# A change to a kernel

A Trainium2 kernel in Tile. Each change is traced through the code before it is run; then its result is given, and at the end why.

## The inputs

From the reference program:

~~~python
D_MODEL = 1024
BATCH = 1
SEQ = 512
DEPTH = 1
CTX_LEN = 256
GRID_W = 64
D_FOURIER = D_MODEL // 2
FOURIER_GROUPS = 4
FOURIER_GROUP_DIM = D_FOURIER // FOURIER_GROUPS
D_REC = D_MODEL - D_FOURIER
REC_HEADS = 4
REC_HEAD_DIM = D_REC // REC_HEADS
CHUNK = 64
SUB_CHUNK = 16
N_EXPERTS = 16
EC_CAPACITY_FACTOR = 2
D_EXPERT = 2816
NORM_EPS = 1e-6
D_IN = D_FOURIER + 5 * D_REC
N_ADA = 6
kernel_name = "hybrid_fnet_hgrn2_ec_moe_dit"
_drawn_inputs = setup_inputs
def setup_inputs(seed: int = 0) -> dict:
    key = jax.random.key(seed)
    ks = jax.random.split(key, 20)
    nrm = lambda k, shape, s: jax.random.normal(k, shape, jnp.float32) * s
    D = D_MODEL
    return {
        "x": nrm(ks[0], (BATCH, SEQ, D), 1.0),
        "c": nrm(ks[1], (BATCH, D), 1.0),
        "ctx": nrm(ks[2], (BATCH, CTX_LEN, D), 1.0),
        "c_ctx": nrm(ks[3], (D,), 1.0),
        "w_ada": nrm(ks[4], (DEPTH, D, N_ADA * D), 0.5 * D ** -0.5),
        "b_ada": nrm(ks[5], (DEPTH, N_ADA * D), 0.01),
        "g_mix": 1.0 + nrm(ks[6], (DEPTH, D), 0.02),
        "w_in": nrm(ks[7], (DEPTH, D, D_IN), D ** -0.5),
        "w_fourier": nrm(ks[8], (DEPTH, FOURIER_GROUPS, FOURIER_GROUP_DIM, FOURIER_GROUP_DIM), FOURIER_GROUP_DIM ** -0.5),
        "lb_logits": nrm(ks[9], (DEPTH + 1, 2, D_REC), 0.5),
        "g_rec": 1.0 + nrm(ks[10], (DEPTH, D_REC), 0.02),
        "w_out": nrm(ks[11], (DEPTH, D, D), D ** -0.5),
        "g_ffn": 1.0 + nrm(ks[12], (DEPTH, D), 0.02),
        "w_router": nrm(ks[13], (DEPTH, D, N_EXPERTS), D ** -0.5),
        "w_exp_gate": nrm(ks[14], (DEPTH, N_EXPERTS, D, D_EXPERT), D ** -0.5),
        "w_exp_up": nrm(ks[15], (DEPTH, N_EXPERTS, D, D_EXPERT), D ** -0.5),
        "w_exp_down": nrm(ks[16], (DEPTH, N_EXPERTS, D_EXPERT, D), D_EXPERT ** -0.5),
        "g_final": 1.0 + nrm(ks[17], (D,), 0.02),
    }
def setup_inputs(seed=0):
    import zlib
    import numpy as np
    out = dict(_drawn_inputs(seed))
    spreads = {}
    factors = {'ctx': 8.0,
     'c_ctx': 8.0,
     'b_ada': 5.599,
     'g_mix': 8.0,
     'lb_logits': 8.0,
     'g_rec': 8.0,
     'g_ffn': 8.0,
     'g_final': 2.871}
    for name, (base, spread) in spreads.items():
        noise = np.random.default_rng([zlib.crc32(name.encode()), seed]).standard_normal(out[name].shape)
        drawn = base * np.exp(spread * noise) if base else spread * noise
        out[name] = __import__('jax').numpy.asarray(drawn.astype(out[name].dtype))
    for name, factor in factors.items():
        out[name] = (out[name] * factor).astype(out[name].dtype)
    return out
~~~

## The kernel

This version passes the check below. Parts that the changes do not touch are left out, as marked.

~~~python
from contextlib import ExitStack
import numpy as np
import concourse.bass as bass
from concourse import mybir
from concourse._compat import with_exitstack
from concourse.masks import make_identity
F32 = mybir.dt.float32
F32R = mybir.dt.float32r
BF16 = mybir.dt.bfloat16
I32 = mybir.dt.int32
AF = mybir.ActivationFunctionType
ALU = mybir.AluOpType
AX = mybir.AxisListType
PSUM = bass.MemoryType.PSUM
P = 128
S = 512
CT = 256
D = 1024
NK = D // P
NH = 4
NE = 16
CAP = 64
DE = 2816
HALF = DE // 2
EPS = 1e-6
# ... lines 26 to 34 stand in the diff
C_GFFN = 72
C_GREC = 80
C_LB = 84
C_WR = 100
C_WF = 228
C_SMALL = 740
# ... lines 41 to 46 left out
NPOS = S // 2 + 1
NEV = S // 4 + 1
def raw(ap, offset, dims):
    return bass.AP(ap.tensor, ap.offset + offset, [list(ap.ap[0])] + [list(d) for d in dims])
@with_exitstack
def hybrid_kernel(ctx: ExitStack, tc, x, ctxt, small, const, pos, w_ada, b_ada, w_in, w_out,
                  wg, wu, wd, g_final, out):
# ... lines 54 to 59 stand in the diff
    def bank(tag, name):
        return ps.tile([P, 512], F32, tag=tag, bufs=NB[tag], name=name)
    pz = ctx.enter_context(tc.tile_pool(name="pz", bufs=1, side="left"))
    pk = tc.alloc_tile_pool(name="pk", bufs=1, side="left")
    p1b = tc.alloc_tile_pool(name="p1b", bufs=1, side="left")
    wst = tc.alloc_tile_pool(name="wst", bufs=1, side="right")
    hl = tc.alloc_tile_pool(name="hl", bufs=1, side="right")
    pc = tc.alloc_tile_pool(name="pc", bufs=1, side="left")
    sm = pz.tile([P, C_SMALL], F32, name="sm")
    ns.dma_start(sm, small)
    cst = pz.tile([P, K_ALL], F32, name="cst")
    ns.dma_start(cst, const)
    ident = pz.tile([P, P], F32, name="ident")
# ... lines 73 to 79 left out
    one = ones[:, 0:1]
# ... lines 81 to 85 left out
    RB, SB = 4, 4
    def raw_tile(name):
        return wst.tile([P, 2, 512], F32, tag="raw", bufs=RB, name=name)
# ... lines 89 to 93 left out
    def split_tile(w, name, low=None):
        wh = wst.tile([P, 2, 512], F32R, tag="wh", bufs=SB, name=f"{name}h")
        wl = wst.tile([P, 2, 512], F32R, tag="wl", bufs=SB, name=f"{name}l")
        ns.copy(wh, w)
        (low or nv).tensor_tensor(wl, w, wh.bitcast(F32), op=ALU.subtract)
        return wh, wl
    def mm3(o, a, b, start, stop):
        nt.matmul(o, lhsT=a[0], rhs=b[0], start=start, stop=False)
        nt.matmul(o, lhsT=a[1], rhs=b[0], start=False, stop=False)
        nt.matmul(o, lhsT=a[0], rhs=b[1], start=False, stop=stop)
    def pick(pair, sl):
        return (pair[0][sl], pair[1][sl])
# ... lines 106 to 119 left out
    def ada_first(hf):
        acc = bank("z", f"adaA{hf}")
        hs = slice(hf * 4, hf * 4 + 4)
        for k in range(NK):
            w = wst.tile([P, 2, 512], F32, tag="wh" if k % 2 else "wl", bufs=SB, name=f"adaw{hf}_{k}")
# ... lines 125 to 130 left out
        tp = bank("m", f"adaT{hf}")
        for i in range(2):
            nt.transpose(tp[:, i * P:(i + 1) * P], row[:, i * P:(i + 1) * P], ident)
        src = raw(tp[:], 0, [[1, 2], [32, 4], [P, 2]])
# ... lines 135 to 144 left out
    fq = p1b.tile([P, NH, 3, S], F32, tag="fq", name="xT_")
# ... lines 146 to 148 left out
    def norm_rows(i, rows):
        junk = p1b.tile([P, D], F32, tag="gg", name=f"junk{i}")
        ns.activation(junk, rows, AF.Square, accum_out=ssq[:, i:i + 1])
        rms_scale(rr[:, i:i + 1], ssq[:, i:i + 1], 1, D)
        nv.tensor_scalar(rows, rows, rr[:, i:i + 1], None, op0=ALU.mult)
    for i in range(4):
        norm_rows(i, xlat[:, i, :])
    for k in range(NK):
        tp = bank("acc", f"xTp{k}")
        for i in range(4):
            nt.transpose(tp[:, i * P:(i + 1) * P], xlat[:, i, k * P:(k + 1) * P], ident)
        if k % 2:
# ... lines 161 to 173 stand in the diff
    lbt = pz.tile([P, 2, 8], F32, name="lbt")
    lbm = pz.tile([P, 8], F32, name="lbm")
    nv.tensor_tensor(lbm, lbl[:, 0, :], lbl[:, 1, :], op=ALU.max)
    nv.tensor_tensor(lbt, lbl, lbm[:, None, :].to_broadcast([P, 2, 8]), op=ALU.subtract)
    ns.activation(lbt, lbt, AF.Exp)
    nv.tensor_tensor(lbm, lbt[:, 0, :], lbt[:, 1, :], op=ALU.add)
    nv.reciprocal(lbm, lbm)
    nv.tensor_tensor(lb.rearrange("p a h -> p (a h)"), lbt[:, 0, :], lbm, op=ALU.mult)
    nv.tensor_scalar(omlb, lb, -1.0, 1.0, op0=ALU.mult, op1=ALU.add)
    class Segment:
        def __init__(self, name, col, rows, with_ctx, low=None):
# ... lines 185 to 209 stand in the diff
                        mm3(self.ac[i], pick(hctx, (ALL, k, slice(i * P, (i + 1) * P))), w, st, sp)
                        yield
                elif self.with_ctx:
                    for i in range(4):
                        cb = slice(i * P, (i + 1) * P)
                        mm3(self.ac[i // 2][:, (i % 2) * CT:(i % 2 + 1) * CT],
                            pick(w, (ALL, cb)), pick(hctx, (ALL, k)),
                            st and i % 2 == 0, sp and i % 2 == 1)
                        if i % 2:
                            yield
        def step(self, kk):
            for _ in self.units(kk):
                pass
    class AdaGroup:
# ... lines 224 to 234 left out
        def finish(self):
# ... lines 236 to 242 left out
            nv.tensor_tensor(row, self.acc, brow, op=ALU.add)
            tp = bank("m", f"adagT{g}")
            for i in range(4):
                nt.transpose(tp[:, i * P:(i + 1) * P], row[:, i * P:(i + 1) * P], ident)
            return row, raw(tp[:], 0, [[32, 4], [P, 4]])
    sq = Segment("q", 512, False, False)
    sff = Segment("ff", 1536, False, True)
    sfb = Segment("fb", 2048, False, True)
    sv = Segment("v", 1024, True, True)
    sg = Segment("g", 2560, False, False, ng)
    su = Segment("u", 0, False, False, ng)
    ada_first(0)
# ... lines 255 to 261 stand in the diff
    sq.load(2)
    sq.load(3)
# ... lines 264 to 270 stand in the diff
        norm_rows(4 + i, xctx[:, i, :])
    for k in range(0, NK, 2):
        tp = bank("c", f"xTc{k}")
        for a in range(2):
            for i in range(2):
                nt.transpose(tp[:, (2 * a + i) * P:(2 * a + i + 1) * P],
                             xctx[:, i, (k + a) * P:(k + a + 1) * P], ident)
# ... lines 278 to 284 stand in the diff
        nv.tensor_tensor(fq[:, i, 2, :], sq.al[i], fq[:, i, 2, :], op=ALU.mult)
    v_lat = [p1b.tile([P, 512], F32, name=f"v{i}") for i in range(4)]
    s0 = p1b.tile([P, 2, NH, P], F32, name="s0")
    v_ctx = [pc.tile([P, 512], F32, name=f"vc{i}") for i in range(2)]
    fctx = [pc.tile([P, NH, CT], F32, name=f"fctx{d}") for d in range(2)]
    def gates_ctx(d, seg):
        for b in range(2):
            hs = slice(2 * b, 2 * b + 2)
            ns.activation(fctx[d][:, hs, :], seg.ac[b].rearrange("p (h n) -> p h n", h=2), AF.Sigmoid)
            for i in (2 * b, 2 * b + 1):
                nv.tensor_scalar(fctx[d][:, i, :], fctx[d][:, i, :], omlb[:, d, i:i + 1],
                                 lb[:, d, i:i + 1], op0=ALU.mult, op1=ALU.add)
# ... lines 297 to 302 left out
    def ctx_states(d):
# ... lines 304 to 314 left out
        for b in range(2):
            tp = bank("m", f"kcT{d}_{b}")
# ... lines 317 to 331 left out
    adabuf = (pk.tile([P, 4, D], F32, tag="rows", name="adabuf0"),
              p1b.tile([P, 2, D], F32, tag="gg", name="adabuf1"))
    ag1, ag2 = AdaGroup(1), AdaGroup(2)
    for kk in range(4):
# ... lines 336 to 342 left out
    gt1b = pk.tile([P, D], F32, tag="gt1", name="gt1b")
# ... lines 344 to 346 left out
    for j in range(2):
        src = arow1[32 * j:32 * j + 1, :]
        ns.dma_start(gt1b[:, j * 512:(j + 1) * 512],
                     bass.AP(src.tensor, src.offset, [list(src.ap[0]), [0, P], [1, 512]]))
    for kk in range(4):
        sff.step(kk)
        ag2.step(2 * kk)
        ag2.step(2 * kk + 1)
    gates_ctx(0, sff)
    for i in range(NH):
        gates_lat(0, sff, i)
    arow2, atp = ag2.finish()
    a2 = pz.tile([P, NK], F32, name="a2")
    nv.scalar_tensor_tensor(a2.rearrange("p (j i) -> p j i", j=2), atp[:, 0:2, :], 1.0,
                            sm[:, C_GFFN:C_GFFN + 8].rearrange("p (j i) -> p j i", j=2),
                            op0=ALU.add, op1=ALU.mult)
    for j in range(2):
# ... lines 364 to 370 stand in the diff
        for n, _ in enumerate(sfb.units(kk)):
            if kk > 0 and n % 8 == 4:
                next(cst0, None)
    for _ in cst0:
        pass
    for i in range(2):
        gates_lat(1, sfb, i)
    gates_ctx(1, sfb)
    for i in range(2, NH):
        gates_lat(1, sfb, i)
# ... lines 381 to 428 stand in the diff
            b = bank("c", f"sc{h}_{l}")
            for c in range(4):
                for qd in range(4):
                    t0 = c * P + qd * 32
# ... lines 433 to 439 stand in the diff
                nv.copy_predicated(dg, mask[:, l][:, None, :].to_broadcast([P, 4, 32]), sc)
        B = 1
        l = 1
# ... lines 443 to 488 stand in the diff
        st = ph.tile([P, 2, 3, P], F32, tag="st", name=f"st{h}")
        order = ((0, 1, 2), (3, 2, 1))
        kts = []
        for d in range(2):
            tp = bank("mz"[d], f"ktp{h}_{d}")
            for i, c in enumerate(order[d]):
                nt.transpose(tp[:, i * P:(i + 1) * P], X[:, 3 * d, c * P:(c + 1) * P], ident)
# ... lines 496 to 501 stand in the diff
            for i, c in enumerate(order[d]):
                nt.matmul(dp[:, i * P:(i + 1) * P], lhsT=kts[d][:, i, :], rhs=v_lat[c][:, hc],
                          start=True, stop=True)
            for i, c in enumerate(order[d]):
# ... lines 506 to 513 stand in the diff
            sf = s0[:, 0, h, :] if c == 0 else st[:, 0, c - 1, :]
            sb = s0[:, 1, h, :] if c == 3 else st[:, 1, 2 - c, :]
# ... lines 516 to 656 stand in the diff
    aff = pz.tile([P, 4, NE], F32, name="aff")
    posm = pz.tile([P, 4, NE], F32, name="posm")
    rr2 = pz.tile([P, 4], F32, name="rr2")
    ss2 = pz.tile([P, 4], F32, name="ss2")
    mx = pz.tile([P, 4], F32, name="mx")
# ... lines 662 to 665 left out
    ng.memset(tri[:, 1, :], 1.0)
    pq = tc.alloc_tile_pool(name="pq", bufs=1, side="right")
    sh2r = pq.tile([P, NK, P], F32, tag="x2t", bufs=2, name="sh2r")
    ng.tensor_copy(sh2r, sh2[:, :, None].to_broadcast([P, NK, P]))
    cand = [pq.tile([NE, (CAP if i else 0) + P], F32, name=f"cand{i}") for i in range(4)]
    junk2 = pq.tile([P, D], F32, name="junk2")
    ssh = pq.tile([P, 4, 2], F32, name="ssh")
    x2ts = {}
# ... lines 674 to 680 stand in the diff
        nv.tensor_tensor(acc_x[:, i, hs], oacc[i][hf], acc_x[:, i, hs], op=ALU.add)
        ns.activation(junk2[:, hs], acc_x[:, i, hs], AF.Square, accum_out=ssh[:, i, hf:hf + 1])
        yield
    def turn_rows(i, hf):
        if hf == 0:
            x2ts[i] = pq.tile([P, NK, P], F32, tag="x2t", bufs=2, name=f"x2t{i}")
        tp = bank("acc" if i < 3 else "c", f"x2tp{i}_{hf}")
        for a in range(4):
            k = 4 * hf + a
            nt.transpose(tp[:, a * P:(a + 1) * P], acc_x[:, i, k * P:(k + 1) * P], ident)
        (nv.tensor_copy if hf and i == 3 else ns.copy)(x2ts[i][:, 4 * hf:4 * hf + 4].rearrange("p a n -> p (a n)"), tp)
# ... lines 692 to 694 left out
        nv.tensor_scalar(r, r, EPS, None, op0=ALU.add)
# ... lines 696 to 703 left out
        ns.activation(af, af, AF.Exp, bias=mx[:, i:i + 1], accum_out=sme[:, i:i + 1])
        nv.reciprocal(sme[:, i:i + 1], sme[:, i:i + 1])
        nv.tensor_scalar(af, af, sme[:, i:i + 1], None, op0=ALU.mult)
    def aff_rows(i):
        tp = bank("acc", f"affT{i}")
# ... lines 709 to 730 left out
        for hf in range(2):
# ... lines 732 to 745 left out
        for hf in range(2):
# ... lines 747 to 749 left out
    tp = bank("m", "leastT")
# ... lines 751 to 756 left out
    nv.tensor_tensor(ge, aff, least, op=ALU.is_ge)
    cp = bank("c", "cum")
    cpv = cp[:, :160].rearrange("p (i t e) -> p i t e", t=2, e=NE)
    for i in range(5):
        for j in range(min(i, 3) + 1):
            nt.matmul(cp[:, i * 32:i * 32 + 32], lhsT=tri[:, 0 if j == i else 1, :],
                      rhs=tied[:, j].rearrange("p t e -> p (t e)"), start=(j == 0), stop=(j == min(i, 3)))
    need = pq.tile([P, NE], F32, name="need")
    tie = pq.tile([P, 4, NE], F32, name="tie")
    needb = need[:, None, :].to_broadcast([P, 4, NE])
    nv.tensor_scalar(need, cpv[:, 4, 0], -1.0, float(CAP), op0=ALU.mult, op1=ALU.add)
    nv.tensor_tensor(posm, cpv[:, :4, 1], needb, op=ALU.min)
    nv.tensor_tensor(tie, cpv[:, :4, 1], tied[:, :, 1], op=ALU.mult)
    nv.tensor_tensor(posm, cpv[:, :4, 0], posm, op=ALU.add)
    nv.tensor_tensor(tie, tie, needb, op=ALU.is_le)
# ... lines 772 to 778 stand in the diff
    gfin = pk.tile([P, D], F32, tag="gt1", name="gfin")
    nslot = NSLOT_L + NSLOT_R
    cnt = [0]
    def slot(name):
        i = cnt[0] % nslot
        cnt[0] += 1
        return (wl_pool if i < NSLOT_L else pe).tile([P, DE], F32, tag=f"w{i}", name=name)
    def load_slot(src, name):
        t = slot(name)
        nc.sync.dma_start(t, src)
        return t
    CH = ((0, 512), (512, 512), (1024, 384))
    def gather(xst, oh, e, k):
# ... lines 792 to 800 left out
        ns.activation(xst[:, k].rearrange("p a j -> p (a j)"), gather.gp[:, o:o + P], AF.Identity,
                      bias=sh2[:, k:k + 1], scale=a2[:, k:k + 1])
    xst = None
    for e in range(NE):
# ... lines 805 to 840 left out
        tp = bank("m", f"ohT{e}")
# ... lines 842 to 849 left out
        for r0 in range(0, NROW, 4):
            n = min(4, NROW - r0)
            tp = bank("c", f"hT{e}_{r0}")
# ... lines 853 to 876 left out
        nv.tensor_tensor(ye, db, gt2b, op=ALU.mult)
        for i in range(4):
            for dh in range(2):
                cb = bank("c", f"cb{e}_{i}_{dh}")
                hs = slice(64 * dh, 64 * dh + 64)
                nt.matmul(cb, lhsT=oht[hs, i * P:(i + 1) * P], rhs=ye[hs, :], start=True, stop=True,
                          tile_position=(64 * dh, 0))
# ... lines 884 to 895 left out
    def down_last(n):
# ... lines 897 to 899 left out
        for ih in range(2):
# ... lines 901 to 904 left out
            for r in range(NROW):
                hs = slice(64 * (r % 2), 64 * (r % 2) + 64)
                nt.matmul(db[hs, :w], lhsT=hidT[:, r, 64 * ih:64 * ih + 64], rhs=t[:, ih % nh, r, :],
                          start=(ih == 0 and r < 2), stop=(ih == 1 and r >= NROW - 2),
                          tile_position=(0, 64 * (r % 2)))
            if ih == 0:
                yield db
    def combine_last(n, db):
# ... lines 913 to 917 left out
        nb = 2 if end else 512 // w
        for b in range(0, 4, nb):
            cb = bank("c", f"cq{n}_{b}")
# ... lines 921 to 931 left out
            bs = slice(b, b + nb)
# ... lines 933 to 943 left out
    front.enter_context(tc.manual_schedule(engines={mybir.EngineType.PE}))
    last = None
    for n in range(len(BLOCKS)):
# ... lines 947 to 950 left out
        for _ in part:
# ... lines 952 to 954 left out
    front.close()
    pe.release()
    wl_pool.release()
    px.release()
    pk.release()
def _shape_constants():
    m = np.arange(S // 2)[:, None]
    n = np.concatenate([np.arange(0, S // 2 + 1, 2), np.arange(1, S // 2, 2)])[None, :]
# ... lines 963 to 969 stand in the diff
    cst[:, K_CC:K_CC + P] = np.cos(ch) / 256.0
    cst[:, K_SC:K_SC + P] = np.sin(ch) / 256.0
    s = (np.arange(P) % 32)[:, None]
    t = np.arange(32)[None, :]
    xor = s ^ t
    for l in range(6):
        lo = 0 if l == 0 else 1 << (l - 1)
        hi = 1 if l == 0 else 1 << l
        cst[:, K_MASK + 32 * l:K_MASK + 32 * l + 32] = (xor >= lo) & (xor < hi)
    cst[:, K_TRI:K_TRI + P] = c[:, None] <= c[None, :]
    cst[:, K_IOTA:K_IOTA + CAP] = np.arange(1, CAP + 1)[None, :]
    return posf.astype(np.float32), cst.astype(np.float32)
def kernel(**inputs):
# ... lines 983 to 996 left out
    posf, cst = _shape_constants()
# ... lines 998 to 1007 left out
    for name, v in ins.items():
        v = np.ascontiguousarray(v)
        arrays[f"in_{name}_dram"] = v
        args.append(nc.dram_tensor(f"in_{name}_dram", v.shape, mybir.dt.from_np(v.dtype),
                                   kind="ExternalInput").ap())
    args.append(nc.dram_tensor("out_0_dram", (S, D), F32, kind="ExternalOutput").ap())
# ... lines 1014 to 1017 left out
~~~

## The check

Each version is built for the chip and then run in the instruction-level simulator with its race detector on. The run must end, and the outputs must be finite and agree with the reference within bounds. A version can fail by a data race, a semaphore race, a deadlock, NaN or inf, wrong values, a read of memory that it has not written, or a refusal by the build. The simulator fills memory that was never written with NaN and refuses most reads of bytes that still belong to an earlier tile. Tile gives a tile its slot at its first write; tiles of one tag take their slots in the order in which the code first writes them, while other ready work may be reordered; a deadlock over slots is found when the kernel is built.

## Change 1, to the kernel above

~~~diff
--- before.py
+++ after.py
@@ -26,9 +26,10 @@
 NROW = HALF // P
 NSLOT_L = 7
 NSLOT_R = 4
-LAG = 6
-FILL = 1.5
-FILL1 = 2.5
+TURN = 3.0
+TURN1 = 1.3
+INIT_AT = 4
+CTXF = 3
 C_COND = 0
 C_BADA = 16
 C_GMIX = 64
@@ -54,6 +55,7 @@
     nc = tc.nc
     nv, ns, ng, nt = nc.vector, nc.scalar, nc.gpsimd, nc.tensor
     ALL = slice(None)
+    EN = mybir.EngineType
     front = ExitStack()
     ps = ctx.enter_context(tc.tile_pool(name="ps", bufs=1, space=PSUM))
     NB = {"acc": 4, "c": 2, "m": 1, "z": 1}
@@ -161,13 +163,19 @@
             ns.copy(xT[:, k, :S], tp)
         else:
             nv.tensor_copy(xT[:, k, :S], tp)
-    hlat = (hl.tile([P, NK, S], F32R, name="hlat_h"), hl.tile([P, NK, S], F32R, name="hlat_l"))
+    hlA = hl.tile([P, 2, 4, S], F32R, name="hlA")
+    hl2 = tc.alloc_tile_pool(name="hl2", bufs=1, side="right")
+    hlB = hl2.tile([P, 2, 4, S], F32R, name="hlB")
+    def lat(k, sl=ALL):
+        t = hlB if k < 4 else hlA
+        return (t[:, 0, k % 4, sl], t[:, 1, k % 4, sl])
     hctx = (pc.tile([P, NK, CT], F32R, name="hctx_h"), pc.tile([P, NK, CT], F32R, name="hctx_l"))
-    def modulate(dst, k, r):
+    def modulate(k, r):
         src = xT[:, k, :S] if r == 0 else xT[:, k, S:]
         nv.tensor_scalar(src, src, a1[:, r, k:k + 1], sh1[:, r, k:k + 1], op0=ALU.mult, op1=ALU.add)
-        ns.copy(dst[0][:, k, :], src)
-        nv.tensor_tensor(dst[1][:, k, :], src, dst[0][:, k, :].bitcast(F32), op=ALU.subtract)
+        hi, lo = lat(k) if r == 0 else pick(hctx, (ALL, k))
+        ns.copy(hi, src)
+        nv.tensor_tensor(lo, src, hi.bitcast(F32), op=ALU.subtract)
     lbl = sm[:, C_LB:C_LB + 16].rearrange("p (l q) -> p l q", l=2)
     lb = pz.tile([P, 2, NH], F32, name="lb")
     omlb = pz.tile([P, 2, NH], F32, name="omlb")
@@ -185,25 +193,43 @@
             self.name, self.col, self.rows, self.with_ctx = name, col, rows, with_ctx
             self.al, self.low = None, low
             self.loaded = {}
+            self.parts = {}
+            self.ahead, self.follow = False, None
+        def split(self, kk, a):
+            if kk not in self.loaded:
+                self.load(kk)
+            if a == 0:
+                self.parts[kk] = [wst.tile([P, 2, 512], F32R, tag=t, bufs=SB, name=f"{self.name}{kk}{t}")
+                                  for t in ("wh", "wl")]
+            w, (wh, wl) = self.loaded[kk], self.parts[kk]
+            ns.copy(wh[:, a], w[:, a])
+            ng.tensor_tensor(wl[:, a], w[:, a], wh[:, a].bitcast(F32), op=ALU.subtract)
         def load(self, kk):
             self.loaded[kk] = load_seg(self.col, kk, f"{self.name}{kk}r")
         def units(self, kk):
-            if kk not in self.loaded:
-                self.load(kk)
             if self.al is None:
                 self.al = [bank("acc", f"{self.name}_l{i}") for i in range(4)]
                 self.ac = [bank("c", f"{self.name}_c{i}") for i in range(2)] if self.with_ctx else []
-            w2 = split_tile(self.loaded.pop(kk), f"{self.name}{kk}", self.low)
+            if kk in self.parts:
+                w2 = self.parts.pop(kk)
+            else:
+                if kk not in self.loaded:
+                    self.load(kk)
+                w2 = split_tile(self.loaded.pop(kk), f"{self.name}{kk}", self.low)
             for a in range(2):
                 k = 2 * kk + a
+                if self.ahead and kk + 1 < 4:
+                    self.split(kk + 1, a)
+                elif self.ahead and self.follow:
+                    self.follow.split(0, a)
                 st, sp = k == 0, k == NK - 1
                 w = pick(w2, (ALL, a))
                 for i in range(4):
                     cb = slice(i * P, (i + 1) * P)
                     if self.rows:
-                        mm3(self.al[i], pick(hlat, (ALL, k, cb)), w, st, sp)
+                        mm3(self.al[i], lat(k, cb), w, st, sp)
                     else:
-                        mm3(self.al[i], pick(w, (ALL, cb)), pick(hlat, (ALL, k)), st, sp)
+                        mm3(self.al[i], pick(w, (ALL, cb)), lat(k), st, sp)
                     yield
                 if self.with_ctx and self.rows:
                     for i in range(2):
@@ -255,7 +281,7 @@
     sq.load(0)
     sq.load(1)
     for k in range(4):
-        modulate(hlat, k, 0)
+        modulate(k, 0)
     sq.step(0)
     sq.step(1)
     ada_first(1)
@@ -264,7 +290,7 @@
     for i in range(2):
         nc.sync.dma_start(xctx[:, i, :], ctxt[i * P:(i + 1) * P])
     for k in range(4, NK):
-        modulate(hlat, k, 0)
+        modulate(k, 0)
     sq.step(2)
     sq.step(3)
     for i in range(2):
@@ -278,7 +304,7 @@
         (ns.copy if k % 4 else nv.tensor_copy)(xT[:, k:k + 2, S:],
                                                tp.rearrange("p (a n) -> p a n", a=2))
     for k in range(NK):
-        modulate(hctx, k, 1)
+        modulate(k, 1)
     fq = p1b.tile([P, NH, 3, S], F32, tag="fq", name="fq")
     for i in range(NH):
         ns.activation(fq[:, i, 2, :], sq.al[i], AF.Sigmoid)
@@ -364,7 +390,6 @@
         src = arow2[64 + 32 * j:65 + 32 * j, :]
         ns.dma_start(gt2b[64 * j:64 * j + 64, :],
                      bass.AP(src.tensor, src.offset, [list(src.ap[0]), [0, 64], [1, 512]]))
-    front.enter_context(tc.manual_schedule(engines={mybir.EngineType.PE}))
     cst0 = ctx_states(0)
     next(cst0)
     for kk in range(4):
@@ -381,48 +406,92 @@
     class Filler:
         def __init__(self):
             self.q = []
+            self.due = []
+            self.new = []
         def add(self, name, gen):
             self.q.append((name, gen))
+        def post(self, fn):
+            self.new.append(fn)
+        def flush(self):
+            for fn in self.due:
+                fn()
+            self.due, self.new = self.new, []
         def take(self, n):
+            c = 0.0
             while n > 0 and self.q:
                 try:
-                    next(self.q[0][1])
+                    c = next(self.q[0][1]) or 0.65
+                    self.flush()
                     n -= 1
                 except StopIteration:
                     self.q.pop(0)
+            if not self.q:
+                self.flush()
+                self.flush()
+            return c
         def until(self, name):
             while any(nm == name for nm, _ in self.q):
                 self.take(1)
+    sg.ahead = su.ahead = True
+    sg.follow = su
+    for a in range(2):
+        sg.split(0, a)
+    gg = p1b.tile([P, NH, S], F32, tag="gg", name="gg")
+    front.enter_context(tc.manual_schedule(engines={EN.PE, EN.DVE, EN.Activation, EN.Pool}))
     fill = Filler()
-    def seg_units(seg):
+    def gate_out(i):
+        ns.activation(gg[:, i, :], sg.al[i], AF.Silu)
+    def g_units():
         for kk in range(4):
-            yield from seg.units(kk)
-    def g_units():
-        yield from seg_units(sg)
-        for i in range(NH):
-            ns.activation(gg[:, i, :], sg.al[i], AF.Sigmoid)
-            nv.scalar_tensor_tensor(gg[:, i, :], sg.al[i], sm[:, C_GREC + i:C_GREC + i + 1], gg[:, i, :],
-                                    op0=ALU.mult, op1=ALU.mult)
-    gg = p1b.tile([P, NH, S], F32, tag="gg", name="gg")
+            for n, _ in enumerate(sg.units(kk)):
+                if kk == 3 and n >= 4:
+                    fill.post(lambda i=n - 4: gate_out(i))
+                yield
     fill.add("g", g_units())
     for _ in ctx_states(1):
-        fill.take(3)
+        fill.take(CTXF)
     pc.release()
-    ph = tc.alloc_tile_pool(name="ph", bufs=1, side="left")
+    ph = tc.alloc_tile_pool(name="ph", bufs=1, side="left", reuse_waits="tile")
     mr = pk.tile([P, 2, NH, S], F32R, tag="rows", name="mr")
     mrh = [mr[:, 0, h, :] for h in range(NH)]
     mrl = [mr[:, 1, h, :] for h in range(NH)]
     HEADS = {}
-    def head_scores(h):
+    INIT = {}
+    def head_init(h):
         f, q = fq[:, h, 0:2, :], fq[:, h, 2, :]
         X = ph.tile([P, 4, S], F32, tag="X", bufs=2, name=f"X{h}")
+        kms = {}
+        def merge(B, g):
+            if g == 0:
+                kms[B] = ph.tile([P, S], F32, tag="km", bufs=2, name=f"km{h}_{B}")
+            ns.copy(kms[B].rearrange("p (n g b) -> p n g b", g=2, b=B)[:, :, g, :],
+                    X[:, 3 * g, :].rearrange("p (n g b) -> p n g b", g=2, b=B)[:, :, g, :])
+        ks = ph.tile([P, S], F32, tag="ks", bufs=1, name=f"ks{h}")
+        Ts = [f]
+        n = S // 2
+        while n >= 4:
+            Ts.append(ph.tile([P, 2, n], F32, tag=f"T{S // n}", bufs=1 if n >= S // 8 else 2, name=f"T{h}_{S // n}"))
+            n //= 2
+        def decay(i):
+            v = Ts[i].rearrange("p s (n g) -> p s n g", g=2)
+            (ng if i < 3 else nv).tensor_tensor(Ts[i + 1], v[:, :, :, 0], v[:, :, :, 1], op=ALU.mult)
+        nv.tensor_tensor(X[:, 1, :], f[:, 1, :], q, op=ALU.mult)
         ns.activation(X[:, 0, :], f[:, 0, :], AF.Identity, bias=one, scale=-1.0)
+        decay(0)
+        decay(1)
+        yield
+        nv.tensor_tensor(X[:, 2, :], f[:, 0, :], q, op=ALU.mult)
         ns.activation(X[:, 3, :], f[:, 1, :], AF.Identity, bias=one, scale=-1.0)
-        ks = ph.tile([P, S], F32, tag="ks", bufs=2, name=f"ks{h}")
-        ng.tensor_tensor(ks, X[:, 0, :], X[:, 3, :], op=ALU.add)
-        nv.tensor_tensor(X[:, 1, :], f[:, 1, :], q, op=ALU.mult)
-        nv.tensor_tensor(X[:, 2, :], f[:, 0, :], q, op=ALU.mult)
-        T = f
+        decay(2)
+        yield
+        merge(1, 0)
+        merge(1, 1)
+        nv.tensor_tensor(ks, X[:, 0, :], X[:, 3, :], op=ALU.add)
+        INIT[h] = (X, ks, kms, merge, Ts, decay)
+        yield
+    def head_scores(h):
+        X, ks, kms, merge, Ts, decay = INIT.pop(h)
+        f, q = fq[:, h, 0:2, :], fq[:, h, 2, :]
         at = ph.tile([P, 4, P], F32, tag="at", bufs=2, name=f"at{h}")
         dg = ph.tile([P, 4, 32], F32, tag="dg", bufs=2, name=f"dg{h}")
         def quads(l, kf, qf):
@@ -433,7 +502,8 @@
                     nt.matmul(b[32 * qd:32 * qd + 32, 32 * c:32 * c + 32],
                               lhsT=kf(t0), rhs=qf(t0), start=True, stop=True,
                               tile_position=(0, 32 * qd))
-            sc = b[:, :P].rearrange("p (c t) -> p c t", c=4)
+            return b[:, :P].rearrange("p (c t) -> p c t", c=4)
+        def take_scores(l, sc):
             if l == 1:
                 ns.copy(dg, sc)
             else:
@@ -443,46 +513,50 @@
         while B < P:
             if B <= 16:
                 nb = 16 // B
-                km = ph.tile([P, S], F32, tag="km", bufs=2, name=f"km{h}_{B}")
-                for g in range(2):
-                    ns.copy(km.rearrange("p (n g b) -> p n g b", g=2, b=B)[:, :, g, :],
-                            X[:, 3 * g, :].rearrange("p (n g b) -> p n g b", g=2, b=B)[:, :, g, :])
-                if B == 4:
-                    quads(0, lambda t0: ks[:, t0:t0 + 32], lambda t0: q[:, t0:t0 + 32])
-                quads(l, lambda t0: km[:, t0:t0 + 32],
-                      lambda t0: raw(X[:], S + t0, [[2 * B, nb], [S + B, 2], [1, B]]))
-                l += 1
+                km = kms.pop(B)
+                sc = quads(l, lambda t0: km[:, t0:t0 + 32],
+                           lambda t0: raw(X[:], S + t0, [[2 * B, nb], [S + B, 2], [1, B]]))
+                sc0 = quads(0, lambda t0: ks[:, t0:t0 + 32], lambda t0: q[:, t0:t0 + 32]) if B == 1 else None
+            else:
+                sc = bank("c", f"sc{h}_b{B}")
+                nq = P // B
+                for c in range(4):
+                    for qd in range(nq):
+                        t0 = c * P + qd * B
+                        tq = c * P + (qd ^ 1) * B
+                        ksl, qsl = (0, 2) if qd % 2 == 0 else (3, 1)
+                        nt.matmul(sc[B * qd:B * qd + B, B * c:B * c + B],
+                                  lhsT=X[:, ksl, t0:t0 + B], rhs=X[:, qsl, tq:tq + B],
+                                  start=True, stop=True, tile_position=(0, B * qd))
+            n = S // (2 * B)
+            XA = X[:, 0:2, :].rearrange("p s (n g b) -> p s n g b", g=2, b=B)[:, :, :, 0, :]
+            XB = X[:, 2:4, :].rearrange("p s (n g b) -> p s n g b", g=2, b=B)[:, :, :, 1, :]
+            Tv = Ts[l - 1].rearrange("p s (n g) -> p s n g", g=2)
+            nv.tensor_tensor(XA, XA, Tv[:, :, :, 1:2].to_broadcast([P, 2, n, B]), op=ALU.mult)
+            if B < 16:
+                merge(2 * B, 0)
+            nv.tensor_tensor(XB, XB, Tv[:, :, :, 0:1].to_broadcast([P, 2, n, B]), op=ALU.mult)
+            if B < 16:
+                merge(2 * B, 1)
+            if l >= 4:
+                decay(l - 1)
+            if B <= 16:
+                take_scores(l, sc)
+                if sc0 is not None:
+                    take_scores(0, sc0)
                 if B == 16:
                     for qd in range(4):
                         qs = slice(32 * qd, 32 * qd + 32)
-                        ng.tensor_copy(at[qs, :, 32 * qd:32 * qd + 32], dg[qs])
+                        ns.copy(at[qs, :, 32 * qd:32 * qd + 32], dg[qs])
             else:
-                b = bank("c", f"sc{h}_b{B}")
-                ng_ = P // B
-                for c in range(4):
-                    for qd in range(ng_):
-                        t0 = c * P + qd * B
-                        tq = c * P + (qd ^ 1) * B
-                        ksl, qsl = (0, 2) if qd % 2 == 0 else (3, 1)
-                        nt.matmul(b[B * qd:B * qd + B, B * c:B * c + B],
-                                  lhsT=X[:, ksl, t0:t0 + B], rhs=X[:, qsl, tq:tq + B],
-                                  start=True, stop=True, tile_position=(0, B * qd))
-                for qd in range(ng_):
+                for qd in range(nq):
                     qs = slice(B * qd, B * qd + B)
                     o = B * (qd ^ 1)
-                    ns.copy(at[qs, :, o:o + B], b[qs, :4 * B].rearrange("p (c t) -> p c t", c=4))
-            n = S // (2 * B)
-            XA = X[:, 0:2, :].rearrange("p s (n g b) -> p s n g b", g=2, b=B)[:, :, :, 0, :]
-            XB = X[:, 2:4, :].rearrange("p s (n g b) -> p s n g b", g=2, b=B)[:, :, :, 1, :]
-            Tv = T.rearrange("p s (n g) -> p s n g", g=2)
-            nv.tensor_tensor(XA, XA, Tv[:, :, :, 1:2].to_broadcast([P, 2, n, B]), op=ALU.mult)
-            nv.tensor_tensor(XB, XB, Tv[:, :, :, 0:1].to_broadcast([P, 2, n, B]), op=ALU.mult)
-            T2 = ph.tile([P, 2, n], F32, tag=f"T{2 * B}", bufs=1 if B == 1 else 2, name=f"T{h}_{2 * B}")
-            (ng if n > 32 else nv).tensor_tensor(T2, Tv[:, :, :, 0], Tv[:, :, :, 1], op=ALU.mult)
-            T = T2
+                    ns.copy(at[qs, :, o:o + B], sc[qs, :4 * B].rearrange("p (c t) -> p c t", c=4))
             B *= 2
+            l += 1
             yield
-        HEADS[h] = (X, T, at)
+        HEADS[h] = (X, Ts[7], at)
     def head_out(h):
         X, T, at = HEADS.pop(h)
         hc = slice(h * P, (h + 1) * P)
@@ -496,6 +570,7 @@
             kt = ph.tile([P, 3, P], F32, tag="kt", bufs=2, name=f"kt{h}_{d}")
             ns.copy(kt.rearrange("p a b -> p (a b)"), tp[:, :384])
             kts.append(kt)
+        PE[0] += 0.65
         yield
         for d in range(2):
             dp = bank("mz"[d], f"dS{h}_{d}")
@@ -506,8 +581,9 @@
                 prev = s0[:, d, h, :] if i == 0 else st[:, d, i - 1, :]
                 nv.scalar_tensor_tensor(st[:, d, i, :], prev, T[:, d, c:c + 1],
                                         dp[:, i * P:(i + 1) * P], op0=ALU.mult, op1=ALU.add)
+        PE[0] += 1.3
         yield
-        op = bank("m", f"o{h}")
+        op = bank("z", f"o{h}")
         for c in range(4):
             oc = op[:, c * P:(c + 1) * P]
             tk = slice(c * P, (c + 1) * P)
@@ -516,141 +592,243 @@
             nt.matmul(oc, lhsT=at[:, c, :], rhs=v_lat[c][:, hc], start=True, stop=False)
             nt.matmul(oc, lhsT=X[:, 2, tk], rhs=sf, start=False, stop=False)
             nt.matmul(oc, lhsT=X[:, 1, tk], rhs=sb, start=False, stop=True)
+            if c % 2:
+                if c == 3:
+                    TAILS.append(head_tail(h, op))
+                PE[0] += 1.3
+                yield
+    TAILS = []
+    def head_tail(h, op):
         y = ph.tile([P, 4, P], F32, tag="y", name=f"y{h}")
         ss = ph.tile([P, 4], F32, tag="oss", name=f"oss{h}")
         rh = ph.tile([P, 4], F32, tag="orr", name=f"orr{h}")
+        yield
         for c in range(4):
             ns.activation(y[:, c, :], op[:, c * P:(c + 1) * P], AF.Square, accum_out=ss[:, c:c + 1])
         rms_scale(rh, ss, 4, P)
+        yield
         for c in range(4):
             ns.activation(y[:, c, :], op[:, c * P:(c + 1) * P], AF.Copy, scale=rh[:, c:c + 1])
         yield
-        yield
-        fill.until("g")
-        yt = bank("z", f"yT{h}")
+        yt = op
         for c in range(4):
             nt.transpose(yt[:, c * P:(c + 1) * P], y[:, c, :], ident)
-        tmp = ph.tile([P, S], F32, tag="ks", bufs=2, name=f"ytmp{h}")
-        nv.tensor_tensor(tmp, yt, gg[:, h, :], op=ALU.mult)
+        PE[0] += 0.43
+        yield
+        tmp = ph.tile([P, S], F32, tag="ytmp", name=f"ytmp{h}")
+        nv.scalar_tensor_tensor(tmp, yt, sm[:, C_GREC + h:C_GREC + h + 1], gg[:, h, :],
+                                op0=ALU.mult, op1=ALU.mult)
         ns.copy(mrh[h], tmp)
         (nv if h == NH - 1 else ng).tensor_tensor(mrl[h], tmp, mrh[h].bitcast(F32), op=ALU.subtract)
         yield
+    raws, wos = {}, {}
+    def load_out(k):
+        raws[k] = raw_tile(f"wo{k}r")
+        nc.sync.dma_start(raws[k].rearrange("p a f -> p (a f)"), w_out[k * P:(k + 1) * P, :])
+    def gate_cols(k, a, eng):
+        eng.tensor_tensor(raws[k][:, a], raws[k][:, a], gt1b[:, a * 512:(a + 1) * 512], op=ALU.mult)
+    def split_high(k, a):
+        if a == 0:
+            wos[k] = [wst.tile([P, 2, 512], F32R, tag=t, bufs=SB, name=f"wo{k}{t}") for t in ("wh", "wl")]
+        ns.copy(wos[k][0][:, a], raws[k][:, a])
+    def split_low(k, a, eng):
+        wh, wl = wos[k]
+        eng.tensor_tensor(wl[:, a], raws[k][:, a], wh[:, a].bitcast(F32), op=ALU.subtract)
+    mf = hlA
+    mix = [(mf[:, 0, g, :], mf[:, 1, g, :]) for g in range(4)] + [(mrh[h], mrl[h]) for h in range(NH)]
+    oacc = {}
+    def out_mm(i, k, hf):
+        mm3(oacc[i][hf], pick(mix[k], (ALL, slice(i * P, (i + 1) * P))), pick(wos[k], (ALL, hf)),
+            k == 0, k == NK - 1)
     FT = {}
-    def fourier():
-        yield from seg_units(su)
+    H = S // 2
+    def after_u():
         u_sb = p1b.tile([P, NH, S], F32, tag="u", name="u_sb")
-        for i in range(4):
-            ns.copy(u_sb[:, i, :], su.al[i])
-        hl.release()
-        FT["pm"] = pm = tc.alloc_tile_pool(name="pm", bufs=1, side="right")
-        FT["mf"] = mf = pm.tile([P, 2, 4, S], F32R, name="mf")
-        FT["pt"] = pt = tc.alloc_tile_pool(name="pt", bufs=1, side="right")
-        ptab = pt.tile([P, 2, 2, NPOS], F32, name="ptab")
-        nc.sync.dma_start(ptab, pos.rearrange("p (a b n) -> p a b n", a=2, b=2))
+        def wo_step(k, n):
+            if n in (0, 2):
+                gate_cols(k, n // 2, ng)
+            elif n in (3, 5):
+                split_high(k, n // 4)
+            elif n in (4, 6):
+                split_low(k, n // 6, ng)
+        for kk in range(4):
+            for n, _ in enumerate(su.units(kk)):
+                if kk == 3 and n >= 4:
+                    fill.post(lambda i=n - 4: ns.copy(u_sb[:, i, :], su.al[i]))
+                if kk == 2 and n == 0:
+                    hl2.release()
+                    FT["pt"] = pt = tc.alloc_tile_pool(name="pt", bufs=1, side="right", reuse_waits="tile")
+                    ptab = pt.tile([P, 2, 2, NPOS], F32, name="ptab")
+                    nc.sync.dma_start(ptab, pos.rearrange("p (a b n) -> p a b n", a=2, b=2))
+                if n == 0:
+                    load_out(kk)
+                if kk > 0:
+                    fill.post(lambda k=kk - 1, n=n: wo_step(k, n))
+                yield 0.65
         ab = pt.tile([P, 2, 512], F32, name="ab")
-        H = S // 2
-        for a in range(2):
+        folds, fts, rs, o = {}, {}, {}, {}
+        def prep(a):
             pb = bank("acc", f"abp{a}")
             nt.matmul(pb, lhsT=cst[:, K_CC + a * P:K_CC + (a + 1) * P], rhs=sm[:, C_WF:C_WF + 512],
                       start=True, stop=True)
-            ns.copy(ab[:, a, :], pb)
-            yield
-        def one(g):
-            gc = slice(g * P, (g + 1) * P)
-            fd = pt.tile([P, 2, H], F32, tag="fd", name=f"fd{g}")
-            be = pt.tile([P, 2], F32, tag="be", bufs=2, name=f"be{g}")
-            ng.memset(fd[:, :, 0:1], 0.0)
-            nv.tensor_tensor(fd[:, 0, 1:], u_sb[:, g, 1:H], u_sb[:, g, S - 1:H:-1], op=ALU.add)
-            nv.tensor_tensor(fd[:, 1, 1:], u_sb[:, g, 1:H], u_sb[:, g, S - 1:H:-1], op=ALU.subtract)
-            ng.tensor_tensor(be[:, 0:1], u_sb[:, g, 0:1], u_sb[:, g, H:H + 1], op=ALU.add)
-            ng.tensor_tensor(be[:, 1:2], u_sb[:, g, 0:1], u_sb[:, g, H:H + 1], op=ALU.subtract)
-            yield
+            fill.post(lambda: ns.copy(ab[:, a, :], pb))
+        def fold(g, eng):
+            u = u_sb[:, g, :]
+            fe = pt.tile([P, H], F32, tag="fe", bufs=2, name=f"fe{g}")
+            be = pt.tile([P, 2], F32, tag="be", bufs=4, name=f"be{g}")
+            ng.memset(fe[:, 0:1], 0.0)
+            eng.tensor_tensor(fe[:, 1:], u[:, 1:H], u[:, S - 1:H:-1], op=ALU.add)
+            eng.tensor_tensor(u[:, S - 1:H:-1], u[:, 1:H], u[:, S - 1:H:-1], op=ALU.subtract)
+            eng.tensor_tensor(be[:, 0:1], u[:, 0:1], u[:, H:H + 1], op=ALU.add)
+            eng.tensor_tensor(be[:, 1:2], u[:, 0:1], u[:, H:H + 1], op=ALU.subtract)
+            folds[g] = fe, be
+        def turned(g):
+            fe, u = folds[g][0], u_sb[:, g, :]
             tp = bank("acc", f"fdT{g}")
-            for a in range(2):
-                for b in range(2):
-                    nt.transpose(tp[:, (2 * a + b) * P:(2 * a + b + 1) * P], fd[:, a, b * P:(b + 1) * P], ident)
-            ft = pt.tile([P, 4, P], F32, tag="fdt", name=f"fdt{g}")
-            ns.copy(ft.rearrange("p a b -> p (a b)"), tp)
-            yield
-            r = pt.tile([P, 2, NPOS], F32, tag="pq", name=f"pq{g}")
+            for a, src in enumerate((fe[:, :P], fe[:, P:], u[:, H:H + P], u[:, H + P:])):
+                nt.transpose(tp[:, a * P:(a + 1) * P], src, ident)
+            fts[g] = pt.tile([P, 4, P], F32, tag="fdt", bufs=2, name=f"fdt{g}")
+            fill.post(lambda: ns.copy(fts[g].rearrange("p a b -> p (a b)"), tp))
+        def positions(g):
+            ft, be = fts[g], folds[g][1]
+            rs[g] = r = pt.tile([P, 2, NPOS], F32, tag="pq", bufs=2, name=f"pq{g}")
+            pps = []
             for a in range(2):
                 pp = bank("acc", f"fp{g}_{a}")
                 for m in range(2):
                     nt.matmul(pp[:, :NPOS], lhsT=ft[:, 2 * a + m, :], rhs=ptab[:, a, m, :],
                               start=(m == 0), stop=(m == 1))
-                if a == 0:
-                    ns.activation(r[:, 0, :NEV], pp[:, :NEV], AF.Identity, bias=be[:, 0:1])
-                    ns.activation(r[:, 0, NEV:], pp[:, NEV:NPOS], AF.Identity, bias=be[:, 1:2])
-                else:
-                    ns.copy(r[:, 1, :], pp[:, :NPOS])
-            yield
-            o = []
-            for a in range(2):
+                pps.append(pp)
+            def evict():
+                ns.activation(r[:, 0, :NEV], pps[0][:, :NEV], AF.Identity, bias=be[:, 0:1])
+                ns.activation(r[:, 0, NEV:], pps[0][:, NEV:NPOS], AF.Identity, bias=be[:, 1:2])
+                ns.copy(r[:, 1, :], pps[1][:, :NPOS])
+            fill.post(evict)
+        def channels(g):
+            o[g] = []
+            for a in (1, 0):
                 pp = bank("acc", f"fo{g}_{a}")
-                nt.matmul(pp[:, :NPOS], lhsT=ab[:, a, gc], rhs=r[:, a, :], start=True, stop=True)
-                o.append(pp)
-            bs = pt.tile([P, NPOS], F32, tag="bs", name=f"bs{g}")
-            ns.copy(bs, o[1][:, :NPOS])
-            tmp = pt.tile([P, S], F32, tag="ft", name=f"ft{g}")
-            nv.tensor_tensor(tmp[:, 0:H + 1:2], o[0][:, :NEV], bs[:, :NEV], op=ALU.subtract)
-            nv.tensor_tensor(tmp[:, 1:H:2], o[0][:, NEV:NPOS], bs[:, NEV:NPOS], op=ALU.subtract)
-            nv.tensor_tensor(tmp[:, S - 2:H:-2], o[0][:, 1:NEV - 1], bs[:, 1:NEV - 1], op=ALU.add)
-            nv.tensor_tensor(tmp[:, S - 1:H:-2], o[0][:, NEV:NPOS], bs[:, NEV:NPOS], op=ALU.add)
-            ns.copy(mf[:, 0, g, :], tmp)
-            nv.tensor_tensor(mf[:, 1, g, :], tmp, mf[:, 0, g, :].bitcast(F32), op=ALU.subtract)
-            yield
-        for g in range(4):
-            yield from one(g)
-    def chain(*gens):
-        for g in gens:
-            yield from g
-    fill.add("u", fourier())
-    streams = [chain(head_scores(0), head_out(0), head_scores(2), head_out(2)),
-               chain(head_scores(1), head_out(1), head_scores(3), head_out(3))]
-    turn = 0
-    quota = 0.0
-    while streams:
-        for i in range(len(streams) if turn >= LAG or len(streams) == 1 else 1):
-            if i < len(streams):
-                try:
-                    next(streams[i])
-                except StopIteration:
-                    streams[i] = None
-                quota += FILL if len(streams) == 2 and turn >= LAG else FILL1
-                n = int(quota)
-                quota -= n
-                fill.take(n)
-        streams = [g for g in streams if g is not None]
-        turn += 1
+                nt.matmul(pp[:, :NPOS], lhsT=ab[:, a, g * P:(g + 1) * P], rhs=rs[g][:, a, :],
+                          start=True, stop=True)
+                o[g].append(pp)
+            fill.post(lambda: ns.copy(rs[g][:, 1, :], o[g][0][:, :NPOS]))
+            fill.post(lambda: out_rows(g))
+        def out_rows(g):
+            oc, bs = o[g][1], rs[g][:, 1, :]
+            tmp = fts[g].rearrange("p a b -> p (a b)")
+            nv.tensor_tensor(tmp[:, 0:H + 1:2], oc[:, :NEV], bs[:, :NEV], op=ALU.subtract)
+            nv.tensor_tensor(tmp[:, 1:H:2], oc[:, NEV:NPOS], bs[:, NEV:NPOS], op=ALU.subtract)
+            nv.tensor_tensor(tmp[:, S - 2:H:-2], oc[:, 1:NEV - 1], bs[:, 1:NEV - 1], op=ALU.add)
+            nv.tensor_tensor(tmp[:, S - 1:H:-2], oc[:, NEV:NPOS], bs[:, NEV:NPOS], op=ALU.add)
+        def out_split(g, low):
+            tmp = fts[g].rearrange("p a b -> p (a b)")
+            if low:
+                ng.tensor_tensor(mf[:, 1, g, :], tmp, mf[:, 0, g, :].bitcast(F32), op=ALU.subtract)
+            else:
+                ns.copy(mf[:, 0, g, :], tmp)
+        def out(i, k):
+            for hf in range(2):
+                out_mm(i, k, hf)
+                yield 0.65
+        prep(0)
+        fill.post(lambda: fold(0, nv))
+        yield 0.43
+        prep(1)
+        fill.post(lambda: fold(1, ng))
+        yield -0.43
+        for g in (0, 2):
+            turned(g)
+            fill.post(lambda: wo_step(3, 0))
+            yield 0.43
+            turned(g + 1)
+            fill.post(lambda: wo_step(3, 2))
+            yield -0.43
+            positions(g)
+            if g == 0:
+                fill.post(lambda: fold(2, nv))
+                fill.post(lambda: wo_step(3, 3))
+                fill.post(lambda: wo_step(3, 5))
+            yield -1.7
+            positions(g + 1)
+            if g == 0:
+                fill.post(lambda: fold(3, ng))
+                fill.post(lambda: wo_step(3, 4))
+            yield -1.7
+            channels(g)
+            if g == 0:
+                fill.post(lambda: wo_step(3, 6))
+            yield -0.85
+            channels(g + 1)
+            fill.post(lambda: out_split(g, False))
+            yield 0.85
+            yield 0
+            fill.post(lambda: out_split(g, True))
+            fill.post(lambda: out_split(g + 1, False))
+            yield 0
+            fill.post(lambda: out_split(g + 1, True))
+            yield -0.1
+        for i in range(2):
+            oacc[i] = [bank("acc", f"op{i}_{hf}") for hf in range(2)]
+        for k in range(4):
+            for i in range(2):
+                yield from out(i, k)
+    fill.add("u", after_u())
+    def all_scores():
+        for h in range(NH):
+            yield from head_scores(h)
+            OUTS.append(head_out(h))
+    OUTS, INITS = [], []
+    def step_outs():
+        for lst in (OUTS, TAILS, INITS):
+            for g in list(lst):
+                if next(g, g) is g:
+                    lst.remove(g)
+    PE = [0.0]
+    def fill_to(t):
+        while PE[0] < t and fill.q:
+            c = fill.take(1)
+            PE[0] += abs(c)
+            if c < 0:
+                break
+    for _ in head_init(0):
+        fill.take(1)
+    for n, _ in enumerate(all_scores()):
+        PE[0] += 1.1 if n % 7 == 2 else 0.55
+        if n % 7 == INIT_AT and n < 21:
+            INITS.append(head_init(n // 7 + 1))
+        step_outs()
+        fill.flush()
+        fill_to(TURN)
+        PE[0] = max(0.0, PE[0] - TURN)
+    oacc[2] = [bank("c", f"op2_{hf}") for hf in range(2)]
+    while OUTS or TAILS:
+        step_outs()
+        fill_to(TURN1)
+        PE[0] = max(0.0, PE[0] - TURN1)
     fill.until("u")
-    pm, pt, mf = FT["pm"], FT["pt"], FT["mf"]
+    front.close()
+    front.enter_context(tc.manual_schedule(engines={EN.PE}))
+    pt = FT["pt"]
     pt.release()
     ph.release()
     p1b.release()
     px = tc.alloc_tile_pool(name="px", bufs=1, side="left", reuse_waits="tile")
     acc_x = px.tile([P, 4, D], F32, name="acc_x")
     wl_pool = tc.alloc_tile_pool(name="wl", bufs=1, side="left", reuse_waits="tile")
-    mix = [(mf[:, 0, g, :], mf[:, 1, g, :]) for g in range(4)] + [(mrh[h], mrl[h]) for h in range(NH)]
-    def load_out(k):
-        w = raw_tile(f"wo{k}r")
-        nc.sync.dma_start(w.rearrange("p a f -> p (a f)"), w_out[k * P:(k + 1) * P, :])
-        wf = w.rearrange("p a f -> p (a f)")
-        nv.tensor_tensor(wf, wf, gt1b, op=ALU.mult)
-        return split_tile(w, f"wo{k}")
-    oacc = [[bank("acc", f"op{i}_{hf}") for hf in range(2)] for i in range(2)]
-    oacc.append([bank("c", f"op2_{hf}") for hf in range(2)])
-    oacc.append([bank("z", "op3_0"), bank("m", "op3_1")])
-    def out_mm(i, k, w, hfs=(0, 1)):
-        for hf in hfs:
-            mm3(oacc[i][hf], pick(mix[k], (ALL, slice(i * P, (i + 1) * P))), pick(w, (ALL, hf)),
-                k == 0, k == NK - 1)
-    for k in range(4):
-        w = load_out(k)
-        if k == 1:
-            nc.sync.dma_start(acc_x, x.rearrange("(i p) d -> p i d", p=P))
-        for i in range(4):
-            out_mm(i, k, w)
-    wlast = [load_out(k) for k in range(4, NK)]
+    nc.sync.dma_start(acc_x, x.rearrange("(i p) d -> p i d", p=P))
+    for k in range(4, NK):
+        load_out(k)
+        for a in range(2):
+            gate_cols(k, a, ng)
+    oacc[3] = [bank("z", "op3_0"), bank("m", "op3_1")]
+    for i in (2, 3):
+        for k in range(4):
+            for hf in range(2):
+                out_mm(i, k, hf)
+            if i == 3:
+                for a in range(2):
+                    split_high(4 + k, a)
+                    split_low(4 + k, a, nv)
     wr = sm[:, C_WR:C_WR + 128].rearrange("p (k e) -> p k e", e=NE)
     w2 = pz.tile([P, NK, NE], F32, name="w2")
     nv.tensor_tensor(w2, wr, a2[:, :, None].to_broadcast([P, NK, NE]), op=ALU.mult)
@@ -674,7 +852,7 @@
     def finish(i, hf):
         for k in range(4, NK, 2):
             for kk in (k, k + 1):
-                out_mm(i, kk, wlast[kk - 4], (hf,))
+                out_mm(i, kk, hf)
             if k + 2 < NK:
                 yield
         hs = slice(hf * 512, (hf + 1) * 512)
@@ -772,7 +950,7 @@
     nv.tensor_tensor(posm, posm, ge, op=ALU.mult)
     nv.tensor_tensor(posm, posm, tie, op=ALU.mult)
     pq.release()
-    pm.release()
+    hl.release()
     wst.release()
     pe = tc.alloc_tile_pool(name="pe", bufs=1, side="right", reuse_waits="tile")
     iota = cst[:, K_IOTA:K_IOTA + CAP]
@@ -963,7 +1141,9 @@
     ph = 2.0 * np.pi * ((m * n) % S) / S
     posf = np.stack([np.cos(ph), np.sin(ph)])
     posf[:, 0] = 0.0
-    posf = posf.reshape(2, 2, P, NPOS).transpose(2, 0, 1, 3).reshape(P, -1)
+    posf = posf.reshape(2, 2, P, NPOS)
+    posf[1] = np.concatenate([np.zeros_like(posf[1, 0, :1]), posf[1].reshape(S // 2, NPOS)[:0:-1]]).reshape(2, P, NPOS)
+    posf = posf.transpose(2, 0, 1, 3).reshape(P, -1)
     c = np.arange(P)
     ch = 2.0 * np.pi * ((c[:, None] * c[None, :]) % P) / P
     cst = np.zeros((P, K_ALL))
~~~

### Trace

1. Hunks in order.
- Constants: LAG/FILL/FILL1 are replaced by TURN, TURN1, INIT_AT, CTXF. `EN` is added.
- hlat becomes hlA and hlB, [P,2,4,S] each (16 KiB per partition), hlB in new pool hl2; `modulate` and `lat` follow.
- Segment: `split` ahead, `parts`, `follow`; tags raw, wh, wl.
- Manual PE order moves later and then covers PE, DVE, ACT and Pool.
- Filler: deferred closures. Gate: Silu, with g_rec moved to the tail.
- Heads: `head_init`, reordered scores, ks bufs 1, T2/T4/T8 bufs 1; output and yT in bank z; new `head_tail`.
- Fourier: in-place fold, reversed sine table, reuse of fdt and pq, mf = hlA. Output projection partly inside the filler, banks acc, then c, z, m.
- `finish` and the pool releases follow.

2. hlA/hlB. `lat(k)` takes hlB for k<4 and hlA otherwise, index k%4: k=0 gives hlB[0], k=3 hlB[3], k=7 hlA[3]. `modulate` writes through the same function. `hl2.release()` runs in `after_u` at kk=2, n=0, whose unit has k=4; the last hlB read is kk=1, k=3. pt then sits over it with tile waits. hlA becomes mf, first written by `out_split`, after su's kk=3. The right side unwinds pt, pq, hl, wst: stack order holds.

3. Split ahead. sg.split(0,0) and (0,1) run first. sg.units(0) pops parts[0] and in each a calls split(1,a). At kk=3 `follow.split(0,a)` fills su's part 0. Are both halves written before use? Half a=1 is written in the a=1 pass of the previous kk, so yes.

Do four wh slots suffice? Around su kk=1: su1, su2, wo0 and the dying su0. At kk=2 (su3 first, then wo1): su2, su3, wo0, wo1. At kk=3: su3, wo0, wo1, wo2. wo3 is split in the Fourier part, once su3 is read out. It never needs five, and each reader that frees a slot is traced earlier. Raw slots: su and wo alternate, and each up to wo2 dies within the next kk.

4. wo_step: n=0,2 gate halves 0,1; n=3,5 high halves (3//4=0, 5//4=1); n=4,6 low halves (4//6=0, 6//6=1). For k=3, steps 0 and 2 are posted in the `g in (0, 2)` loop without `if g == 0`, so raws[3] is multiplied by gt1b twice. Does the second product reach a result? Steps 3, 5, 4, 6 are posted only at g=0, the last with channels(0), and have been emitted before turned(2). Only the spent raw tile changes. Wasted work, not a fault.

5. Late binding. `fill.post(lambda: out_split(g + 1, True))` captures the generator's own g. It is posted before `yield -0.1`; the flush of that take only moves it to due. If the next flush came from turned(2), g would be 2 and mf low of group 1 would be lost. Yet -0.1 makes `fill_to` break, and the score loop calls `fill.flush()` before the next `fill_to`, with g still 0. The second loop (`while OUTS or TAILS`) has no such flush, so the turn matters.

Estimate: 64 seg units at 0.65 are 41.6, with 3 units taken in head_init(0) and 3 per yield of ctx_states(1), whose body is left out. Turns 0–6 leave 21−4.4=16.6, turns 7–13 about 11.6. With two ctx yields, 55 units (35.75) remain and su ends near n=18 or 19. Fourier breaks once each at prep, turned, both positions and channels(0); from n=19 these fall at n=19 to 23. channels(1) and its tail take n=24 and 25, and the flush comes at n=26, inside 0..27. More ctx yields make it earlier. The case closes with little slack. For g=2 the variable stays 2, and (3, True) is emitted long before k=3 reads it.

6. Other deferred work. fold(0) is posted at prep(0) and run by the flush after prep(1) at the latest, before turned(0). The ft0 copy runs at the flush after turned(1), before positions(0). evict(0) runs by the flush after positions(1), before channels(0); evict(1) by the one after channels(0). u_sb copy 3 runs at prep(0)'s flush. Acc banks: each new tile finds the one four back with its reader already emitted, except some whose reader comes one unit later on ACT without depending on that matmul.

7. Fold arithmetic. Odd part m lands at location S−m, so H+j holds m=256−j; H itself keeps u[H]. The new table has row 0 zero and row j = old row 256−j, from `[:0:-1]`. These match. The output of the in-place subtract equals its in1 exactly, and tensor_tensor has no 2-port mode by the Trainium skill's VectorE page, so the half-split overlap hazard does not arise. `be` reads u[0] and u[H], unchanged. channels runs a=1 first; bs = copy of the a=1 product and oc = a=0, as before.

8. Heads. Ts has 8 entries; B=1 uses Ts[0], B=64 Ts[6]; decay(0..2) in init, decay(l−1) from l=4 makes Ts[4]..Ts[7] one step early. X[:,0:2] changes only in XA and X[:,2:4] only in XB, so merging after each equals the old merge at the next B. Level 0 now runs at B=1 after `ns.copy(dg, sc)`, and ks is taken from the unmodified X. head_init(1) is stepped at n=4,5,6; INIT is set at 6, popped at 7. T2 is rewritten at n=4 after its last read at n=1; T8 at n=5 after n=3. X2 is written at n=11, after head_out(0)'s last read at n=10.

9. Bank z. head_out(0): n=7 ktp, 8 dS, 9 and 10 o. Tail: 11 squares, 12 scale, 13 transposes, 14 tmp. At n=14 OUTS is stepped first: ktp1_1 needs z while tmp0 is traced after it. A deadlock? PE waits for tmp0 on DVE; tmp0 needs the n=13 transposes and gg, and the DVE work before it needs only earlier PE work. The ACT copy of ktp1_1 stands before mrh's copy, not before tmp0. No cycle. The removed `fill.until("g")`: 32 g units are done near n=8, so gg is written before n=14.

10. Gate. yt·g_rec·silu equals the former product; one PSUM input, a [P,1] scalar. Silu is on the ScalarE list of the Trainium skill. Projection: k 0–3 start at k==0, k 4–7 close in `finish`; wo{4+k} takes the wh slot after out_mm(3,k), its last reader. Pool touches no PSUM: fold, gate_cols and splits are SBUF only.

11. Space: pt grows about 1 KiB, while ph loses T4/T8 copies (1.5 KiB), and ks gives up 2 KiB to ytmp. The net is slightly smaller.

12. Weighing: no certain fault was met. The riskiest access is mf's low half of group 1 through the late-bound g, closed by `fill.flush()` in the score loop; next is z at n=14, closed by tmp0 needing nothing later on PE. The forecast is a pass, with leftover risk in the hidden ctx_states yields and slot cycles under four manual queues.

Verdict before the run: it passes the check (chance of passing: 80 in 100).

### Result

The version passed the check.

## Why change 1 passed

A near version was refused by the build:

~~~text
ValueError: Not enough space for pool "pt" with 18.21875 kb per partition, max_allocated=0 in MemoryType.SB. There was 17.71875 kb per partition left
  Pool allocated at kernel.py:660
  line 1195, in kernel: hybrid_kernel(tc, *args)
~~~

From that version to this one:

~~~diff
--- before.py
+++ after.py
@@ -471,5 +471,5 @@
         n = S // 2
         while n >= 4:
-            Ts.append(ph.tile([P, 2, n], F32, tag=f"T{S // n}", bufs=1 if n == S // 2 else 2, name=f"T{h}_{S // n}"))
+            Ts.append(ph.tile([P, 2, n], F32, tag=f"T{S // n}", bufs=1 if n >= S // 8 else 2, name=f"T{h}_{S // n}"))
             n //= 2
         def decay(i):
~~~

The tightest place is SBUF space when pool `pt` is allocated beside `ph`. The near version's refusal says `pt` wanted 18.21875 kb with 17.71875 kb left, so it was 512 bytes short.

The request can be recounted with tiles padded to 32 bytes: `ptab` 4128, `ab` 4096, `fe` 2 × 1024, `be` 4 × 32, `fdt` 2 × 2048, `pq` 2 × 2080. That is 18656 bytes, which is exactly 18.21875 KiB. The old `pt` tiles, counted the same way, come to 17568 bytes, so the change adds 1088.

The line that pays is `bufs=1 if n >= S // 8 else 2`. With `S // 8` = 64 it also covers n = 128 and n = 64, dropping one T4 copy (1024 bytes) and one T8 copy (512). That frees 1536 bytes, leaving 19.21875 KiB and 1 KiB spare. The near line, `n == S // 2`, kept both copies.

One buffer is enough because of `INIT_AT = 4`. The next head's `decay(0)` and `decay(1)` come at n=4, after T2's last read at n=1 and T4's at n=2. `decay(2)` comes at n=5, after T8's last read at n=3.

The space rule comes from the message; the slot order comes from the code.

On a chip. No chip run of this version is shown, and a pass in the simulator leaves that open.

The trace in hindsight. The forecast was right. Step 11 decided it: 1536 bytes freed against 1088 added, a net 448 smaller. Step 8 supports it, though it omits T4.

Step 6 is false in "except some whose reader comes one unit later on ACT": counting four back through the Fourier acc tiles, every earlier reader is already emitted.

Step 9 is false in "32 g units are done near n=8". With step 5's own count of 9 units already taken, 23 remain (14.95), which end at n=6.

Step 5 is false in "mf low of group 1 would be lost": a flush after turned(2) would call `out_split(3, True)`, and `fts` gets its entry 3 only in turned(3), so the lookup would raise a KeyError while the kernel is built.

Step 5 rests on a guess at the left-out yields of `ctx_states`. The pass settles, for the simulator only, its late-bound `g` and step 9's order on bank z.

To carry over. When a change doubles buffers in one pool and pays with single buffers in another live at the same time, add up both pools in padded bytes. Then check that each single-buffered tile's last read precedes its next write in emitted order, or, as in step 9, that the read needs neither that write nor anything behind it.
